# A change to a kernel

A Trainium2 kernel in Tile. Each change is traced through the code before it is run; then its result is given, and at the end why.

## The inputs

From the reference program:

~~~python
D_MODEL = 1024
BATCH = 1
SEQ = 2048
DEPTH = 2
CTX_LEN = 256
GRID_W = 64
INNER = D_MODEL
HEAD_DIM = 64
A_WIDTH = INNER // 2
B_WIDTH = INNER - A_WIDTH
B_HEADS = B_WIDTH // HEAD_DIM
B_KV_HEADS = B_HEADS // 4
KV_WIDTH = B_KV_HEADS * HEAD_DIM
CONV_WIDTH = 31
Q_BLOCK = 128
ROPE_THETA = 10000.0
C_WIDTH = INNER // 2
C_GROUPS = 4
C_GROUP_DIM = C_WIDTH // C_GROUPS
D_WIDTH = INNER - C_WIDTH
D_HEADS = D_WIDTH // HEAD_DIM
NA_ROWS = 8
NA_COLS = 16
EPS = 1e-6
NEG_INF = -1e30
N_AB = (DEPTH + 1) // 2
N_CD = DEPTH // 2
AB_Q_OFF = 2 * A_WIDTH
AB_K_OFF = AB_Q_OFF + B_WIDTH
AB_V_OFF = AB_K_OFF + KV_WIDTH
AB_Z_OFF = AB_V_OFF + KV_WIDTH
AB_IN = AB_Z_OFF + INNER
CD_Q_OFF = C_WIDTH
CD_K_OFF = CD_Q_OFF + D_WIDTH
CD_V_OFF = CD_K_OFF + D_WIDTH
CD_Z_OFF = CD_V_OFF + D_WIDTH
CD_IN = CD_Z_OFF + INNER
kernel_name = "hybrid_prefix_dit_conv_gqa_fnet_natten"
_drawn_inputs = setup_inputs
def setup_inputs(seed: int = 0) -> dict:
    key = jax.random.key(seed)
    ks = iter(jax.random.split(key, 32))
    nrm = lambda shape, s: jax.random.normal(next(ks), shape, jnp.float32) * s
    gain = lambda shape: 1.0 + nrm(shape, 0.05)
    return {
        "x": nrm((BATCH, SEQ, D_MODEL), 1.0),
        "c": nrm((BATCH, D_MODEL), 1.0),
        "ctx": nrm((BATCH, CTX_LEN, D_MODEL), 1.0),
        "c_ctx": nrm((D_MODEL,), 1.0),
        "ab_w_ada": nrm((N_AB, D_MODEL, 3 * D_MODEL), 0.5 * D_MODEL ** -0.5),
        "ab_b_ada": nrm((N_AB, 3 * D_MODEL), 0.01),
        "ab_norm_g": gain((N_AB, D_MODEL)),
        "ab_w_in": nrm((N_AB, D_MODEL, AB_IN), D_MODEL ** -0.5),
        "ab_conv_w": nrm((N_AB, CONV_WIDTH, A_WIDTH), CONV_WIDTH ** -0.5),
        "ab_conv_b": nrm((N_AB, A_WIDTH), 0.01),
        "ab_ln_g": gain((N_AB, A_WIDTH)),
        "ab_ln_b": nrm((N_AB, A_WIDTH), 0.01),
        "ab_q_norm_g": gain((N_AB, HEAD_DIM)),
        "ab_k_norm_g": gain((N_AB, HEAD_DIM)),
        "ab_w_out": nrm((N_AB, INNER, D_MODEL), INNER ** -0.5),
        "cd_w_ada": nrm((N_CD, D_MODEL, 3 * D_MODEL), 0.5 * D_MODEL ** -0.5),
        "cd_b_ada": nrm((N_CD, 3 * D_MODEL), 0.01),
        "cd_norm_g": gain((N_CD, D_MODEL)),
        "cd_w_in": nrm((N_CD, D_MODEL, CD_IN), D_MODEL ** -0.5),
        "cd_w_fourier": nrm((N_CD, C_GROUPS, C_GROUP_DIM, C_GROUP_DIM), C_GROUP_DIM ** -0.5),
        "cd_rpb": nrm((N_CD, D_HEADS, 2 * NA_ROWS - 1, 2 * NA_COLS - 1), 0.1),
        "cd_w_out": nrm((N_CD, INNER, D_MODEL), INNER ** -0.5),
        "final_norm_g": gain((D_MODEL,)),
    }
def setup_inputs(seed=0):
    import zlib
    import numpy as np
    out = dict(_drawn_inputs(seed))
    spreads = {}
    factors = {'ctx': 4.538,
     'ab_b_ada': 8.0,
     'ab_norm_g': 8.0,
     'ab_conv_b': 8.0,
     'ab_ln_g': 8.0,
     'ab_ln_b': 8.0,
     'ab_q_norm_g': 8.0,
     'ab_k_norm_g': 8.0,
     'cd_b_ada': 8.0,
     'cd_norm_g': 7.412,
     'cd_rpb': 8.0}
    for name, (base, spread) in spreads.items():
        noise = np.random.default_rng([zlib.crc32(name.encode()), seed]).standard_normal(out[name].shape)
        drawn = base * np.exp(spread * noise) if base else spread * noise
        out[name] = __import__('jax').numpy.asarray(drawn.astype(out[name].dtype))
    for name, factor in factors.items():
        out[name] = (out[name] * factor).astype(out[name].dtype)
    return out
~~~

## The kernel

This version passes the check below. Parts that the changes do not touch are left out, as marked.

~~~python
import itertools
import math
from contextlib import ExitStack
import numpy as np
import concourse.bass as bass
import concourse.tile as tile
from concourse import mybir
from concourse.masks import make_identity
F32 = mybir.dt.float32
F32R = mybir.dt.float32r
BF16 = mybir.dt.bfloat16
AF = mybir.ActivationFunctionType
ALU = mybir.AluOpType
AX = mybir.AxisListType
PSUM = bass.MemoryType.PSUM
DRAM = bass.MemoryType.DRAM
P = 128
D = 1024
KT = D // P
S = 2048
L = 256
T = S + L
NT = T // P
EPS = 1e-6
BIG = 1e30
HEADS = 8
CONV = 31
HALO = CONV // 2
def rope_table():
    t = np.arange(S)
    nf = 16
    inv = 10000.0 ** (-np.arange(nf, dtype=np.float64) / nf)
# ... lines 33 to 49 left out
class Stream:
    def __init__(self):
        self.exps, self.small, self.norms, self.products, self.now = [], [], [], [], 0
    def later(self, queue, f, steps):
        queue.append((self.now + steps, f))
    def due(self, queue, n=1, wait=True):
        for _ in range(n):
            if queue and (queue[0][0] <= self.now or not wait):
# ... lines 58 to 65 left out
class Build:
    def __init__(self, tc, ins, out, dbg=None, upto=99):
        self.tc, self.nc, self.I, self.O = tc, tc.nc, ins, out
        self.dbg = dbg or {}
        self.upto = upto
    def pool(self, es, name, bufs=1, space=None, side=None):
        kw = {"space": space} if space is not None else {}
        if side is not None:
            kw["side"] = side
        if space is not DRAM:
            kw["reuse_waits"] = "tile"
        return es.enter_context(self.tc.tile_pool(name=name, bufs=bufs, **kw))
# ... lines 78 to 113 left out
    def dram(self, name, shape, dtype=F32):
        return self.dp.tile(shape, dtype, name=name)
    def setup(self):
# ... lines 117 to 123 left out
        self.ones = cp.tile([P, P], F32, name="ones")
# ... lines 125 to 133 left out
        self.v_d = self.dram("v_d", [NT, P, P])
        self.conv_d = self.dram("conv_d", [4, P, T])
        self.gz_d = self.dram("gz_d", [KT, P, T])
        self.yb_d = self.dram("yb_d", [4, P, T])
        self.x1_d = [self.dram(f"x1_{i}", [P, D]) for i in range(NT)]
        self.f_d = [self.dram(f"f{g}", [P, S]) for g in range(4)]
        self.q2_d = [self.dram(f"q2_{m}", [2, P, S]) for m in range(4)]
        self.k2_d = [self.dram(f"k2_{m}", [2, P, T]) for m in range(4)]
        self.v2_d = self.dram("v2_d", [T, HEADS, P])
        self.gz2_d = self.dram("gz2_d", [KT, P, S])
        self.yc_d = [self.dram(f"yc{g}", [P, S]) for g in range(4)]
        self.yd_d = [self.dram(f"yd{g}", [P, S]) for g in range(4)]
        self.gate_d = [self.dram(f"gate{a}", [2, D]) for a in range(2)]
        self.pat_d = self.dram("pat_d", [9, HEADS, P, 512])
        self.w_d = [self.dram(f"w_d{i}", [2, 2, P, 1024]) for i in range(11)]
# ... lines 149 to 152 left out
    def conditions(self, sp, pp, tag):
        nc, cp, I = self.nc, self.cp, self.I
        rows = sp.tile([16, P], F32, name="rows", tag="tab")
        nc.sync.dma_start(rows[0:8], I["c"][0].rearrange("(k p) -> k p", p=P))
        nc.sync.dma_start(rows[8:16], I["c_ctx"].rearrange("(k p) -> k p", p=P))
        th = sp.tile([16, P], F32, name="th", tag="tab")
        nc.scalar.activation(th[:], rows[:], AF.Tanh, scale=0.5)
        nc.vector.scalar_tensor_tensor(out=th[:], in0=th[:], scalar=1.0, in1=rows[:], op0=ALU.add, op1=ALU.mult)
        nc.vector.tensor_scalar(out=th[:], in0=th[:], scalar1=0.5, scalar2=None, op0=ALU.mult)
        pt = pp.tile([P, 512], F32, name="pt", tag=tag)
        nc.tensor.transpose(pt[:, :16], th[:], self.ident[:16, :16])
        src = pt[:, :16].rearrange("p (c k) -> p k c", c=2)
        self.cs = cp.tile([P, KT, 32], F32, name="cs")
        nc.vector.memset(self.cs[:], 0.0)
        nc.vector.tensor_copy(self.cs[:, :, 0:2], src)
        self.sel = cp.tile([P, 2], F32, name="sel")
        nc.vector.tensor_reduce(
            out=self.sel[:], in_=self.ident[:].rearrange("p (g r) -> p r g", g=4)[:, 0:2], axis=AX.X, op=ALU.add
        )
        self.mod = []
        for layer in range(2):
# ... lines 174 to 178 left out
            for i in range(2):
# ... lines 180 to 183 left out
                bias.append(t)
            nc.vector.scalar_tensor_tensor(
                out=bias[1][:], in0=bias[1][:], scalar=1.0, in1=gc[:], op0=ALU.add, op1=ALU.mult
            )
            self.mod.append((sh, sc, gc, bias))
    def adaln(self, layer, j, raw, psum, mo, brow=None):
        nc, I = self.nc, self.I
        w = I["cd_w_ada" if layer else "ab_w_ada"][0]
        sh, sc, gc, bias = self.mod[layer]
        for kh in range(2):
            nc.sync.dma_start(
                raw[kh], w[kh * 512 : kh * 512 + 512, j * 256 : j * 256 + 256].rearrange("(k p) n -> p k n", p=P)
            )
        if j >= 8:
            b = self.I["cd_b_ada" if layer else "ab_b_ada"]
            nc.sync.dma_start(brow, b[0:1, j * 256 : j * 256 + 256].broadcast_to((2, 256)))
        yield 1
        bank = psum()
        ps, pt = bank[:, 0:256], bank[:, 256:512]
        for kh in range(2):
            for g in range(4):
                nc.tensor.matmul(
                    ps[32 * g : 32 * g + 32], self.cs[:, kh * 4 + g], raw[kh][:, g], start=kh == 0, stop=kh == 1
                )
        yield 1
        nc.scalar.activation(mo, ps, AF.Copy)
        yield 1
        if j >= 8:
            nc.tensor.matmul(pt[0:2], self.sel[:], mo, start=True, stop=True)
            yield 1
            nc.vector.tensor_tensor(out=mo[0:2], in0=pt[0:2], in1=brow, op=ALU.add)
            nc.sync.dma_start(self.gate_d[layer][:, (j - 8) * 256 : (j - 7) * 256], mo[0:2])
        else:
            for i in range(2):
                nc.tensor.matmul(
                    pt[:, 2 * i : 2 * i + 2], mo[:, i * P : (i + 1) * P], self.sel[:], start=True, stop=True
                )
            yield 1
            cols = slice(2 * (j % 4), 2 * (j % 4) + 2)
            wide = lambda t: t[:, cols].unsqueeze(2).broadcast_to((P, 2, 2))
            dst = (sh, sc)[j // 4][:, cols]
            src = pt[:, 0:4].rearrange("p (k c) -> p k c", c=2)
            if j >= 4:
                nc.vector.tensor_tensor(out=dst, in0=src, in1=wide(gc), op=ALU.mult)
                src = dst
            nc.vector.tensor_tensor(out=dst, in0=src, in1=wide(bias[j // 4]), op=ALU.add)
    W0 = [0, 8, 24, 32]
    QUADS = [(0, 3), (1, 5), (3, 7), (5, 8)]
    def patterns(self, sp):
        nc, I = self.nc, self.I
        rp = sp.tile([120, 31], F32, name="rp")
        nc.sync.dma_start(rp[:], I["cd_rpb"][0].rearrange("h r c -> (h r) c"))
        nc.vector.tensor_scalar(out=rp[:], in0=rp[:], scalar1=-1.0, scalar2=None, op0=ALU.mult)
        big = sp.tile([P, 512], F32, name="big")
        nc.gpsimd.memset(big[:], BIG)
        t_d = self.dram("toep", [3, 16, 120, 32])
        put = lambda o, i: self.tc.keep_in_program_order(nc.sync.dma_start(o, i))
        yield 1
        for kind, t in ((0, 0), (1, 1), (2, 3)):
            for a in range(4):
                put(
                    t_d[kind, 4 * a : 4 * a + 4].rearrange("w h c -> h w c"),
                    big[:120, :128].rearrange("p (w c) -> p w c", w=4),
                )
            for wq in range(16):
                w = 16 * t + wq
                c0 = min(max(w - 8, 0), 48)
                put(
                    t_d[kind, wq, :, c0 - self.W0[t] : c0 - self.W0[t] + 16], rp[:, c0 - w + 15 : c0 - w + 31]
                )
                if wq % 4 == 3:
                    yield 1
        for rk, i in ((0, 0), (1, 1), (2, 3)):
            base = 4 * self.QUADS[i][0]
            for kind in range(3):
                for h in range(HEADS):
                    put(self.pat_d[rk * 3 + kind, h], big[:])
                    if h % 4 == 3:
                        yield 1
                for r in range(8):
                    row = 8 * i + r
# ... lines 265 to 282 left out
        for src in sources:
# ... lines 284 to 287 left out
    def prep_scale(self, pools, xs):
        nc = self.nc
        jp, sp = pools[1:3]
        for xt in xs:
            jk = jp.tile([P, D], BF16, name="jk", tag="jk")
            st = sp.tile([P, 4], F32, name="st", tag="st")
# ... lines 294 to 306 left out
    def prep_tiles(self, hp, n, name):
        return [hp.tile([P, KT, n * P], F32R, name=f"{a}_{name}", tag=a) for a in ("hi", "lo")]
    def prep_steps(self, pools, layer, xs, conds, hl, eng=None):
        nc = self.nc
        eng = eng or nc.gpsimd
        tp, pp = pools[4:]
# ... lines 313 to 321 left out
        for k in range(KT):
            pt = pp.tile([P, 512], F32, name="ptr", tag="ptr")
# ... lines 324 to 371 left out
    def mm_channel(self, ps, w, h, c, cols, ks=range(KT)):
# ... lines 373 to 389 left out
    def split(self, hi, lo, src, eng=None):
# ... lines 391 to 393 left out
    def ab_proj(self):
        nc, I, cp = self.nc, self.I, self.cp
# ... lines 396 to 399 left out
        with ExitStack() as es:
            up = self.pool(es, "up", 4)
            accp = self.pool(es, "accp", 2)
            sp = self.pool(es, "sp", 4)
            hp = self.pool(es, "hp", 3)
            rp = self.pool(es, "rp", 2)
# ... lines 406 to 411 left out
            tp = self.pool(er, "tp", 3, side="right")
            gp = self.pool(er, "gp", 6, side="right")
            qp = self.pool(er, "qp", 3, side="right")
# ... lines 415 to 426 left out
            taps, late = [], []
            def small():
                rows = zp.tile([CONV, 512], F32, name="cwrows", tag="tz")
                nc.sync.dma_start(rows[:], I["ab_conv_w"][0])
                for c in range(4):
                    pt = pt_p.tile([P, 512], F32, name="cwt", tag="ptr")
# ... lines 433 to 459 left out
            def conv(u, ch, half):
# ... lines 461 to 467 left out
                for tap in range(1, CONV):
                    ins = nc.vector.scalar_tensor_tensor(
# ... lines 470 to 479 left out
            def norm_block(b):
                src = [self.x_tile(i) for i in range(3 * b, 3 * b + 3)]
# ... lines 482 to 517 left out
            def ada_tiles():
                quarter = lambda t: t.rearrange("p (k n) -> p k n", n=256)
                big = [
                    hp.tile([P, KT, 384], F32, name="adaraw", tag=("hi", "lo")[i % 2])[:].rearrange("p k n -> p (k n)")
# ... lines 522 to 532 left out
            tiles, raw_u = ada_tiles()
# ... lines 534 to 552 left out
            first = steps(0)
# ... lines 554 to 595 left out
            for half in range(2):
                blocks = range(3 * half, 3 * half + 3)
                for ti, (kind, j) in enumerate(tasks):
# ... lines 599 to 603 left out
                    nk, nj = tasks[(ti + 1) % 11]
# ... lines 605 to 608 left out
                    if kind in "guz":
# ... lines 610 to 618 left out
                        last = half == 0 and ti == len(tasks) - 1
# ... lines 620 to 655 left out
    def qk(self, qp, q2, q3, sp, pt_p, rope_d, ps, tt, kind, j, nh):
        nc = self.nc
        cols = nh * 64
# ... lines 659 to 663 left out
        st = sp.tile([P, 12], F32, name="qst", tag="qst")
# ... lines 665 to 672 left out
        t1 = qp.tile([P, 4, 64], F32, name="t1", tag="t1")
        nc.gpsimd.tensor_tensor(
            out=t1[:, :nh], in0=raw[:, :nh], in1=tab[:, 0:1].broadcast_to((P, nh, 64)), op=ALU.mult
        )
        pair = lambda a: a.rearrange("p h (i a) -> p h i a", a=2)
        nc.gpsimd.tensor_tensor(
            out=pair(sq[:, :nh]), in0=pair(raw[:, :nh])[:, :, :, ::-1],
            in1=pair(tab[:, 1:2]).broadcast_to((P, nh, 32, 2)), op=ALU.mult,
        )
        nc.vector.tensor_tensor(out=t1[:, :nh], in0=t1[:, :nh], in1=sq[:, :nh], op=ALU.add)
        hl = q3.tile([P, 4, 2, 64], F32R, name="hl", tag="hl")
        if kind == "q":
            nc.scalar.activation(hl[:, :, 0], t1[:], AF.Copy)
            nc.vector.tensor_tensor(out=hl[:, :, 1], in0=t1[:], in1=hl[:, :, 0].bitcast(F32), op=ALU.subtract)
        else:
            nc.scalar.activation(hl[:, 0], t1[:, :2], AF.Copy)
            nc.vector.tensor_tensor(out=hl[:, 1], in0=t1[:, :2], in1=hl[:, 0].bitcast(F32), op=ALU.subtract)
        if kind == "kv":
            vv = q2.tile([P, P], F32, name="vv", tag="vv")
            nc.scalar.activation(vv[:], ps[:, 128:256], AF.Copy)
            nc.scalar.dma_start(self.v_d[tt], vv[:])
        yield 1
        pt = pt_p.tile([P, 4, P], F32R, name="ptr", tag="ptr")
        n = 4 if kind == "q" else 2
        for h in range(n):
            nc.tensor.transpose(pt[:, h], hl[:, h].rearrange("p a d -> p (a d)"), self.identr[:])
        sg = q2.tile([P, 4, P], F32, name="sg", tag="sg")
        nc.scalar.activation(sg[:, :n], pt[:, :n].bitcast(F32), AF.Copy)
        ts = slice(tt * P, (tt + 1) * P)
        if kind == "q":
# ... lines 703 to 706 left out
    def load_kv(self):
        nc = self.nc
        self.kv_es = ExitStack()
        kp = self.pool(self.kv_es, "kp", 1, side="right")
        self.kt = []
        for kv in range(2):
            rows = slice(kv * 64, kv * 64 + 64)
            hi = kp.tile([P, T], F32R, name=f"k{kv}h")
            lo = kp.tile([65, T], F32R, name=f"k{kv}l")
# ... lines 716 to 718 left out
            nc.vector.tensor_copy(
                lo[64:65].rearrange("p (a n) -> p a n", n=P),
                self.ones[64:65].unsqueeze(1).broadcast_to((1, NT, P)),
            )
            self.kt.append((hi, lo))
        self.vt = kp.tile([P, NT, P], F32, name="vt")
        nc.sync.dma_start(self.vt[:], self.v_d[:].rearrange("i p n -> p i n"))
    def ab_attention(self):
        nc = self.nc
        with ExitStack() as es:
            kt, vt = self.kt, self.vt
            self.out_es = ExitStack()
            self.wo = self.pool(self.out_es, "wo", 1)
            self.wout = [self.wo.tile([P, KT, 512], F32R, name=f"wout0{a}") for a in range(2)]
            self.chp = {n: self.pool(self.out_es, "ch" + n, b) for n, b in (("y", 4), ("g", 1), ("cv", 2), ("sq", 1), ("yb", 1), ("sm", 2))}
            es.enter_context(self.kv_es)
# ... lines 735 to 745 stand in the diff
            ps_m = self.pool(es, "psm", 2, PSUM)
# ... lines 747 to 761 stand in the diff
            def at(step, order, f):
                events.setdefault(step, []).append((order, len(events.get(step, ())), f))
            state = {}
            def load_q(i):
                b, hp = units[i]
                qs = qp.tile([P, 2, 256], F32R, name="q", tag="q")
                for j in range(2):
                    nc.sync.dma_start(qs[:, j].bitcast(F32), self.qs_d[2 * hp + j][:, b * 256 : b * 256 + 256])
                st = sp.tile([P, 4, 4], F32, name="ast", tag="ast")
                state[i] = {"q": qs, "st": st}
            def load_high(i):
                b, hp = units[i]
                qm = state[i]["qm"] = mp.tile([65, 2, 256], F32R, name="qm", tag="qm")
                for j in range(2):
                    nc.sync.dma_start(qm[0:64, j].bitcast(F32), self.qs_d[2 * hp + j][0:64, b * 256 : b * 256 + 256])
            def chunk(i, c):
                b, hp = units[i]
                s = state[i]
                ps = ps_m.tile([P, 1024], F32, name="m", tag="m")
                key = kt[hp // 2][0]
                if b and c < 8:
                    parts = [(c // 2, c % 2 * 1024 + x * 512, 512) for x in range(2)]
                else:
                    parts = [(qt, 2048 if b else 0, 256) for qt in range(4)]
                for x, (qt, a, n) in enumerate(parts):
                    lhs = s["q"][:, qt // 2, (qt % 2) * P : (qt % 2) * P + P]
                    nc.tensor.matmul(ps[:, x * n : x * n + n], lhs, key[:, a : a + n], start=True, stop=True)
                if len(parts) == 2:
                    nc.vector.tensor_reduce(
                        out=s["st"][:, c // 2, c % 2 : c % 2 + 1], in_=ps[:], axis=AX.X, op=ALU.min
                    )
                else:
                    nc.vector.tensor_reduce(
                        out=s["st"][:, :, 2 if b else 3], in_=ps[:].rearrange("p (q n) -> p q n", q=4), axis=AX.X, op=ALU.min
                    )
            def shift_row(i):
                s = state[i]
                st = s["st"]
                if units[i][0]:
                    nc.vector.tensor_reduce(out=st[:, :, 3:4], in_=st[:, :, 0:3], axis=AX.X, op=ALU.min)
                row = sp.tile([P, 4], F32R, name="sr", tag="sr")
                nc.vector.tensor_scalar(out=row[:], in0=st[:, :, 3], scalar1=-1.0, scalar2=None, op0=ALU.mult)
                for qt in range(4):
                    to = s["qm"][64:65, qt // 2, (qt % 2) * P : (qt % 2) * P + P].bitcast(F32)
                    nc.sync.dma_start(to.rearrange("o (n f) -> o n f", f=1), row[:, qt : qt + 1].bitcast(F32))
            def score(i, k):
                b, hp = units[i]
                s = state[i]
                ps = ps_s.tile([P, 512], F32, name="s", tag="s")
                for x, key in (("q", 0), ("qm", 1)):
                    nc.tensor.matmul(
                        ps[:], kt[hp // 2][key][:, k * P : k * P + P], s[x][:].rearrange("p j n -> p (j n)"),
                        start=key == 0, stop=key == 1,
                    )
# ... lines 816 to 838 stand in the diff
                    s["accd" if k == 0 else "accp"] = s["pr"][k]
                    return
                dve = by_dve(i)
                mine, eng, name = (dve, nc.vector, "accd") if k in dve else ([x for x in range(NT) if x not in dve], nc.gpsimd, "accp")
                x = mine.index(k)
                if x == 0:
                    return
                if x == 1:
                    s[name] = ap.tile([P, 512], F32, name=name, tag=name)
                first_in = s["pr"][mine[0]] if x == 1 else s[name]
# ... lines 849 to 882 stand in the diff
            def fold(i):
                s = state[i]
                y = s["y"] = yp.tile([P, 256], F32, name="yb", tag="yb")
                nc.scalar.activation(y[0:64], s["o"][64:128, 0:256], AF.Copy)
                nc.scalar.activation(y[64:128], s["o"][0:64, 256:512], AF.Copy)
            def store(i):
                b, hp = units[i]
                s = state.pop(i)
                y, o = s["y"], s["o"]
                nc.gpsimd.tensor_tensor(out=y[0:64], in0=y[0:64], in1=o[0:64, 0:256], op=ALU.add)
                nc.gpsimd.tensor_tensor(out=y[64:128], in0=y[64:128], in1=o[64:128, 256:512], op=ALU.add)
                nc.sync.dma_start(self.yb_d[hp, :, b * 256 : b * 256 + 256], y[:])
            bind = lambda f, *a: lambda: f(*a)
# ... lines 896 to 920 stand in the diff
            chains = [itertools.chain(self.out_norm(pt_of, b), self.out_gate(b)) for b in range(2)]
            self.normed, self.chained = {}, {}
            parts = []
            ada = []
            for layer, j in [(0, j) for j in range(8, 12)] + [(1, j) for j in range(12)]:
                ada.append((layer, j))
            slots = itertools.cycle("yyyyg")
            def ada_part(layer, j):
                t = self.chain_tile(next(slots), 2048, "adaraw")
                raw = [t[:, kh * 1024 : kh * 1024 + 1024].rearrange("p (k n) -> p k n", k=4) for kh in range(2)]
                brow = abr.tile([2, 256], F32, name="brow", tag="brow")[:] if j >= 8 else None
                f = self.adaln(layer, j, raw, pt_of, self.chain_tile("sm", 1028, "mo")[:, 0:256], brow)
                next(f)
                return f
            def extra(s):
                if s >= 24 and s % 8 == 0:
                    next(pats, None)
                n, r = divmod(s - ADA0, ADA1)
                if r == 0 and 0 <= n < len(ada):
                    ada[n] = ada_part(*ada[n])
                n, r = divmod(s - ADA0 - ADA2, ADA1)
                if r < 4 and 0 <= n < len(ada):
                    next(ada[n], None)
                k, r = divmod(s - 420, 18)
                if r == 0 and 0 <= k < KT:
                    parts.append(self.load_wout_part(self.wout_raw(wor), self.I["ab_w_out"][0], k, 0, nc.vector))
# ... lines 947 to 961 left out
            for f in [pats] + chains + parts:
                for _ in f:
                    pass
    def load_wout_part(self, raw, w, k, n, eng):
        ins = self.nc.sync.dma_start(raw, w[k * P : (k + 1) * P, n * 512 : n * 512 + 512])
        if n == 0:
            self.tc.keep_in_program_order(ins)
        yield 1
# ... lines 970 to 973 left out
    def mm_out(self, ps, yh, yl, n, cols, order):
        nc = self.nc
        wh, wl = self.wout[2 * n : 2 * n + 2]
        for k in order:
            nc.tensor.matmul(ps, yh[:, k, cols], wh[:, k], start=k == order[0], stop=False)
            nc.tensor.matmul(ps, yh[:, k, cols], wl[:, k], start=False, stop=False)
            nc.tensor.matmul(ps, yl[:, k, cols], wh[:, k], start=False, stop=k == order[-1])
    def chain_tile(self, tag, n, name, dtype=F32):
        return self.chp[tag].tile([P, n], dtype, name=name, tag=tag)
    def out_norm(self, psum, b):
        nc = self.nc
        lg = self.lg
        bs = slice(b * 256, b * 256 + 256)
        cv, sq = (self.chain_tile(n, 1024, n)[:].rearrange("p (c t) -> p c t", c=4) for n in ("cv", "sq"))
# ... lines 988 to 990 left out
        st = te[:, 1024:1028]
        nc.sync.dma_start(cv, self.conv_d[:, :, bs].rearrange("c p t -> p c t"))
        yield 1
# ... lines 994 to 1022 left out
        pr = psum()
# ... lines 1024 to 1062 left out
        nc, I = self.nc, self.I
# ... lines 1064 to 1127 left out
    def cd_proj(self):
        nc, I = self.nc, self.I
        w = I["cd_w_in"][0]
        with ExitStack() as es:
            er = es.enter_context(ExitStack())
            xp, jp, sp, _, tp = self.cd_pools
            hp = {0: self.pool(es, "chp0", 1), 2: self.pool(es, "chp2", 1)}
            rp = self.pool(es, "crp", 2)
# ... lines 1136 to 1151 left out
            for half in range(2):
                for ti, (kind, j) in enumerate(tasks):
# ... lines 1154 to 1164 left out
                    if kind == "v":
                        for b in blocks:
                            for i in range(2 if b == "c" else 4):
# ... lines 1168 to 1171 left out
                                src = ps[:, :256].rearrange("p (h d) -> p h d", h=4)
# ... lines 1173 to 1184 left out
                    for c, b in order:
# ... lines 1186 to 1199 left out
                        else:
                            hl = op.tile([P, 2, 512], F32R, name="khl", tag="khl")
                            hi, lo, src = hl[:, 0, :n], hl[:, 1, :n], ps[:, :n]
                            if kind == "q":
                                hi, lo = (a.rearrange("p (t r c) -> p r t c", t=4, r=8) for a in (hi, lo))
                                src = src.rearrange("p (r t c) -> p r t c", t=4, r=8)
                            self.split(hi, lo, src)
                            if kind == "q":
                                dst = self.q2_d[m][:, :, b * 512 : b * 512 + 512]
                            else:
                                o = 0 if b == "c" else 256 + b * 512
                                dst = self.k2_d[m][:, :, o : o + n]
                            nc.sync.dma_start(dst.rearrange("a p t -> p a t"), hl[:, :, :n].bitcast(F32))
    def fourier_early(self, psum):
        nc, I = self.nc, self.I
        self.f_es = es = ExitStack()
        tp = self.f_tmp = self.pool(es, "ftmp", 1, side="right")
# ... lines 1217 to 1236 left out
    def fold(self, g, gp, psum):
        nc = self.nc
        tp, ep = self.f_tmp, self.f_ep
# ... lines 1240 to 1292 left out
    def fourier(self):
        nc = self.nc
        with ExitStack() as es:
            es.enter_context(self.f_es)
            rp = self.pool(es, "frp", 3)
# ... lines 1298 to 1313 left out
    def dft(self, g, ps_y, ap, yp):
# ... lines 1315 to 1317 left out
        for q in range(4):
            ps = ps_y.tile([P, 512], F32, name="py", tag="py")
# ... lines 1320 to 1334 left out
            sums.append(ps)
        y = yp.tile([P, S], F32, name="yf", tag="yf")
# ... lines 1337 to 1339 left out
        nc.vector.tensor_tensor(out=even[:, 513:1024][:, ::-1], in0=ca[:, 1:], in1=sa[:, 1:], op=ALU.add)
        nc.vector.tensor_copy(y[:, 1024:1025], edge[:, 1:2])
        nc.vector.tensor_tensor(out=odd[:, 0:512], in0=co, in1=so, op=ALU.subtract)
        nc.vector.tensor_tensor(out=odd[:, 512:1024][:, ::-1], in0=co, in1=so, op=ALU.add)
        nc.scalar.dma_start(self.yc_d[g][:], y[:])
    def natten(self):
        nc = self.nc
        with ExitStack() as es:
# ... lines 1348 to 1350 left out
            kp = [None, self.pool(self.n_es, "nk1", 1, side="right")]
            kp[0] = self.pool(even, "nk0", 1, side="right")
            prp = self.pool(es, "nprob", 16)
            vp = self.pool(es, "nvp", 3)
            tp = self.pool(es, "npt", 6)
            wor = self.pool(es, "nwor", 4)
            y2p = self.pool(es, "ny2", 3)
            sp = self.pool(es, "nsp", 20)
            bias = ExitStack()
            bp = self.pool(bias, "nbp", 1)
            ps_s = self.pool(es, "nps", 2, PSUM)
            ps_t = self.pool(es, "npst", 3, PSUM)
            ps_a = self.pool(es, "npsa", 1, PSUM)
            LAG, TO_EXP, TO_SUM, OFF = 5, 3, 2, 2
            kind_of = [0, 1, 1, 2]
            units = [(h, t) for h in range(HEADS) for t in range(4)]
            jobs = [[("c", kk)] for kk in range(2)] + [[1, 2], [3, 4], [5, 6], [0, 7]]
            users = {0: (0, 1), 1: (0, 2), 2: (0, 2), 3: (1, 3), 4: (1, 3), 5: (2, 4), 6: (2, 4), 7: (3, 4)}
            q = Stream()
            pats = []
            for i in range(3):
                p = bp.tile([P, 3, 768], F32, name=f"pat{i}")
# ... lines 1373 to 1403 stand in the diff
                    vc = kp[h % 2].tile([P, 2, P], F32R, name="nvc", tag="nvc")
                    nc.sync.dma_start(vc[:].bitcast(F32), self.v2_d[0:256, h].rearrange("(i p) d -> p i d", p=P))
                    ctxs[h] = vc
                v = vp.tile([P, 8, P], F32R, name="nv", tag="nv")
                vx = self.v2_d[256:, h].rearrange("(q r c) d -> r c q d", r=4, c=64)
                for r in range(4):
                    nc.sync.dma_start(v[r * 32 : r * 32 + 32].bitcast(F32), vx[r, self.W0[t] : self.W0[t] + 32])
                vals[u] = v
            def following(u):
                n = units.index(u) + 1
                return units[n] if n < len(units) else None
            def scores(u):
                h, t = u
                if u == units[0]:
# ... lines 1418 to 1421 left out
                for i in range(4):
                    pr = prp.tile([P, 768], F32, name="npr", tag="npr")
                    probs[u].append(pr)
                    left[id(pr)] = 1
                    yield (lambda i=i, pr=pr: score(h, t, i, pr))
            def score(h, t, i, pr):
                qt, ks = heads[h]
                qa, qb = self.QUADS[i]
                n = (qb - qa) * 128
                ps = ps_s.tile([P, 1024], F32, name="ns", tag="ns")
                lhs = qt[:, i * 512 + t * P : i * 512 + t * P + P]
                for a in range(2):
                    nc.tensor.matmul(ps[:, 256:512], lhs, ks[a][:, 0:256], start=a == 0, stop=a == 1)
                for a in range(2):
                    win = ks[a][:, 256:].rearrange("p (r c) -> p r c", c=64)
# ... lines 1437 to 1440 left out
                st = sp.tile([P, 4], F32, name="nst", tag="nst")
                n += 256
                pat = pats[kind_of[t]]
                def evict():
                    nc.vector.tensor_tensor_reduce(
                        out=pr[:, :n], in0=ps[:, 256 : 256 + n], in1=pat[:, kind_of[i], :n],
                        scale=1.0, scalar=3e38, op0=ALU.add, op1=ALU.min, accum_out=st[:, 0:1],
                    )
                    q.later(q.exps, expo, TO_EXP)
                def expo():
                    nc.scalar.activation(
                        pr[:, :n], pr[:, :n], AF.Exp, bias=st[:, 0:1], scale=-1.0, accum_out=st[:, 1:2]
                    )
                    q.later(q.small, normalise, TO_SUM)
                def normalise():
                    left[id(pr)] = 0
                    nc.vector.reciprocal(st[:, 2:3], st[:, 1:2])
                    nc.gpsimd.tensor_scalar(
                        out=pr[:, :n], in0=pr[:, :n], scalar1=st[:, 2:3], scalar2=1.0, op0=ALU.mult, op1=ALU.mult
# ... lines 1460 to 1471 left out
            def transposes(prs, ji, u):
                h, t = u
                vc, v = ctxs[h], vals[u]
                pt = ps_t.tile([P, 512], F32, name="npt", tag="npt")
# ... lines 1476 to 1496 left out
            def multiply(hi, lo, mms, ji, u):
                if ji == 0:
                    cur["av"] = ps_a.tile([P, 512], F32, name="nav", tag="nav")
                av = cur["av"]
                end = ji == len(jobs) - 1
                for mi, (vv, a, b, dst) in enumerate(mms):
                    d = av[:, dst : dst + b - a]
                    nc.tensor.matmul(d, vv, hi[:, a:b], start=ji == 0, stop=False)
                    nc.tensor.matmul(d, vv, lo[:, a:b], start=False, stop=end and mi == len(mms) - 1)
                if not end:
                    return
                h, t = u
                del vals[u]
                m = h // 2
                if m not in youts:
                    youts[m] = yp.tile([P, S], F32, name="yd", tag="yd")
                y = youts[m]
                a, o = (slice(0, 64), slice(64, 128)) if h % 2 == 0 else (slice(64, 128), slice(0, 64))
                dst = y[a].rearrange("p (r c) -> p r c", c=64)[:, :, t * 16 : t * 16 + 16]
                y2 = y2p.tile([P, 512], F32, name="ny2", tag="ny2")
                y3 = y2p.tile([P, 512], F32, name="ny3", tag="ny3")
                nc.scalar.activation(y2[:], av[:], AF.Copy)
                nc.sync.dma_start(y3[a], y2[o])
                def add():
                    nc.gpsimd.tensor_tensor(
                        out=dst, in0=y2[a].rearrange("p (r c) -> p r c", c=16),
                        in1=y3[a].rearrange("p (r c) -> p r c", c=16), op=ALU.add,
                    )
                    if h % 2 == 1 and t == 3:
                        nc.sync.dma_start(self.yd_d[m][:], y[:])
                q.later(q.norms, add, 10)
# ... lines 1528 to 1530 left out
            def first_block():
                bias.close()
                qp = self.pool(self.n_es, "nq0", 1, side="right")
                y = qp.tile([P, KT, 256], F32, name="y0")
                yh, yl = (qp.tile([P, KT, 256], F32R, name=f"y0{a}") for a in "hl")
                gz = yl[:].bitcast(F32)
                self.first = y, yh, yl
# ... lines 1538 to 1542 left out
                for _ in range(Q1):
                    yield
                for k in range(7):
                    nc.gpsimd.tensor_tensor(out=y[:, k], in0=y[:, k], in1=gz[:, k], op=ALU.mult)
                    if k % 2 == 1 or k == 6:
                        yield
                        ks = slice(k & 6, k + 1)
                        nc.scalar.activation(yh[:, ks], y[:, ks], AF.Copy)
                        yield
                        nc.vector.tensor_tensor(
                            out=yl[:, ks], in0=y[:, ks], in1=yh[:, ks].bitcast(F32), op=ALU.subtract
                        )
            def extra(i, j):
                if (i, j) == (28, 5):
                    even.close()
# ... lines 1558 to 1563 stand in the diff
                    next(f)
                    parts.append((now + WO2, f))
                for f in [f for d, f in parts if d == now]:
                    next(f, None)
                if now == Q0:
                    parts.extend((Q0 + d, f) for f in [first_block()] for d in range(20))
                    next(parts[-1][1])
            self.stream(q, units, scores, [4] * len(units), steps, transposes, multiply, LAG, OFF, True, extra)
            for _, f in parts:
                next(f, None)
            self.last_y = youts[3]
    def stream(self, q, units, scores, counts, steps, transposes, multiply, lag, off, gap, extra=None):
# ... lines 1576 to 1578 left out
        with self.tc.manual_schedule(engines=engines):
            chunks = (f for u in units for f in scores(u))
# ... lines 1581 to 1585 left out
            for i, u in enumerate(units):
                vs = steps(u)
                n = len(vs)
                for j, v in enumerate(vs):
# ... lines 1590 to 1595 left out
                    else:
                        while len(q.products) > lag:
                            last = q.products[0]
                            multiply(*q.products.pop(0))
                            if gap and last[3] == 5:
# ... lines 1601 to 1606 left out
            while q.products:
                multiply(*q.products.pop(0))
            q.due(q.norms, 9, False)
    def cd_out(self):
        nc, I = self.nc, self.I
        with ExitStack() as es:
# ... lines 1613 to 1615 left out
            sp = self.pool(es, "qsp", 4)
# ... lines 1617 to 1648 left out
            for b in range(8):
# ... lines 1650 to 1653 left out
                for i, n in pairs:
# ... lines 1655 to 1667 left out
                    st = sp.tile([P, 4], F32, name="qst2", tag="qst2")
# ... lines 1669 to 1701 left out
~~~

## The check

Each version is built for the chip and then run in the instruction-level simulator with its race detector on. The run must end, and the outputs must be finite and agree with the reference within bounds. A version can fail by a data race, a semaphore race, a deadlock, NaN or inf, wrong values, a read of memory that it has not written, or a refusal by the build. The simulator fills memory that was never written with NaN and refuses most reads of bytes that still belong to an earlier tile. Tile gives a tile its slot at its first write; tiles of one tag take their slots in the order in which the code first writes them, while other ready work may be reordered; a deadlock over slots is found when the kernel is built.

## Change 1, to the kernel above

~~~diff
--- before.py
+++ after.py
@@ -735,11 +735,11 @@
             qp = self.pool(es, "aq", 4)
             mp = self.pool(es, "aqm", 3)
             patp = self.pool(es, "apat", 1)
-            tp = self.pool(es, "apt", 9)
+            tp = self.pool(es, "apt", 8)
             abr = self.pool(es, "abr", 2)
             ap = self.pool(es, "aacc", 2)
-            op = self.pool(es, "aout", 3)
-            rp = self.pool(es, "asum", 1)
+            op = self.pool(es, "aout", 4)
+            rp = self.pool(es, "asum", 2)
             yp = self.pool(es, "ayp", 2)
             wor = self.pool(es, "wor", 2)
             sp = self.pool(es, "asp", 4)
@@ -747,15 +747,13 @@
             ps_s = self.pool(es, "pss", 2, PSUM)
             ps_a = self.pool(es, "psa", 1, PSUM)
             ps_c = self.pool(es, "psc", 1, PSUM)
-            self.inv_d = [self.dram(f"inv{a}", [1, 512]) for a in range(2)]
-            AHEAD, LAG, SUM, RATE = 7, 3, 2, 2
+            self.inv_d = [self.dram(f"inv{a}", [1, 512]) for a in range(4)]
+            AHEAD, SUM, RATE, GROUP = 7, 1, 2, 6
             TAIL = 6
             CH0, CH1, CH2 = 220, 6, 376
-            ADA0, ADA1, ADA2 = -8, 8, 26
-            CHAIN = (3, 7, 8, 11, 17, 19, 20)
-            units = [(b, hp) for kv in range(2) for b in range(1, 9) for hp in (2 * kv, 2 * kv + 1)]
-            for hp in range(4):
-                units.insert(4 * hp, (0, hp))
+            ADA0, ADA1, ADA2 = 4, 8, 26
+            units = [(0, hp) for hp in range(4)]
+            units += [(b, hp) for kv in range(2) for b in range(1, 9) for hp in (2 * kv, 2 * kv + 1)]
             tiles = [NT if b else 2 for b, _ in units]
             first = [sum(tiles[:i]) for i in range(len(units))]
             events = {}
@@ -816,23 +814,24 @@
                 pr = tp.tile([P, 512], F32, name="pr", tag="pr")
                 nc.scalar.activation(pr[:], ps[:], AF.Exp, scale=-1.0)
                 s.setdefault("pr", {})[k] = pr
-            def multiply(i, k):
+            def multiply(i, first_k, n):
                 b, hp = units[i]
                 s = state[i]
-                if k == 1:
+                if first_k == 0:
                     s["av"] = ps_a.tile([P, 512], F32, name="av", tag="av")
                 kv = hp // 2
-                for x in range(2):
+                for k in range(first_k, first_k + n):
+                    x = k % 2
                     nc.tensor.matmul(
-                        s["av"][x * 64 : x * 64 + 64], vt[:, k - 1 + x, kv * 64 : kv * 64 + 64], s["pr"][k - 1 + x][:],
-                        start=k == 1, stop=k == tiles[i] - 1,
+                        s["av"][x * 64 : x * 64 + 64], vt[:, k, kv * 64 : kv * 64 + 64], s["pr"][k][:],
+                        start=k < 2, stop=k >= tiles[i] - 2,
                     )
             def unload(i):
                 s = state[i]
                 s["o"] = op.tile([P, 512], F32, name="o", tag="o")
                 nc.scalar.activation(s["o"][:], s["av"][:], AF.Copy)
             def by_dve(i):
-                return [2, 4, 8, 10, 14, 16, 17] if i < len(units) - 1 else list(range(TAIL, NT))
+                return [4, 5, 10, 11, 15, 16, 17] if i < len(units) - 1 else list(range(TAIL, NT))
             def add(i, k):
                 s = state[i]
                 if tiles[i] == 2:
@@ -849,34 +848,24 @@
                 eng.tensor_tensor(out=s[name][:], in0=first_in[:], in1=s["pr"][k][:], op=ALU.add)
             def total(i):
                 s = state[i]
-                pt = s["tot"] = ps_s.tile([P, 512], F32, name="s", tag="s")
+                pt = ps_m.tile([P, 1024], F32, name="m", tag="m")
                 if i == len(units) - 1:
                     for x in ("accp", "accd"):
-                        nc.tensor.matmul(pt[:], self.ones[:], s[x][:], start=x == "accp", stop=x == "accd")
+                        nc.tensor.matmul(pt[:, 0:512], self.ones[:], s[x][:], start=x == "accp", stop=x == "accd")
                     s["r"] = rp.tile([P, 512], F32, name="r", tag="r")
-                    nc.vector.reciprocal(s["r"][:], pt[:])
+                    nc.vector.reciprocal(s["r"][:], pt[:, 0:512])
                     return
-                for x, name in enumerate(("accd", "accp")):
-                    nc.tensor.matmul(pt[x * 64 : x * 64 + 64], self.ones[:, 0:64], s[name][:], start=True, stop=True)
-            def spread(i):
-                s = state[i]
-                if "r" in s:
-                    return
-                row = rp.tile([65, 512], F32, name="srow", tag="srow")
-                nc.scalar.activation(row[:], s["tot"][0:65], AF.Copy)
-                s["rc"] = sp.tile([P, 2, 4], F32, name="rc", tag="rc")
-                for x in range(2):
-                    nc.sync.dma_start(s["rc"][:, x], row[64 * x : 64 * x + 1].rearrange("o (p f) -> o p f", f=4))
-            def invert(i):
-                s = state[i]
-                if "r" in s:
-                    return
-                rc = s["rc"]
-                nc.vector.tensor_tensor(out=rc[:, 0], in0=rc[:, 0], in1=rc[:, 1], op=ALU.add)
-                nc.vector.reciprocal(rc[:, 0], rc[:, 0])
-                nc.sync.dma_start(self.inv_d[i % 2].rearrange("o (p f) -> (o p) f", f=4), rc[:, 0])
+                for f in range(4):
+                    for x in ("accp", "accd"):
+                        nc.tensor.matmul(
+                            pt[:, f : f + 1], s[x][:, f * P : f * P + P], self.ones[:, 0:1], start=x == "accp", stop=x == "accd"
+                        )
+                rc = sp.tile([P, 4], F32, name="rc", tag="rc")
+                nc.vector.reciprocal(rc[:], pt[:, 0:4])
+                inv = self.inv_d[i % 4]
+                nc.sync.dma_start(inv.rearrange("o (f p) -> (o p) f", p=P), rc[:])
                 s["r"] = rp.tile([P, 512], F32, name="r", tag="r")
-                nc.sync.dma_start(s["r"][:], self.inv_d[i % 2][:].broadcast_to((P, 512)))
+                nc.sync.dma_start(s["r"][:], inv[:].broadcast_to((P, 512)))
             def divide(i):
                 s = state[i]
                 nc.gpsimd.tensor_tensor(out=s["o"][:], in0=s["o"][:], in1=s["r"][:], op=ALU.mult)
@@ -896,25 +885,38 @@
             time = float("inf")
             for i in reversed(range(len(units))):
                 n = 9 if units[i][0] else 1
-                time = min(time - RATE, first[i] - AHEAD)
-                last = time
-                for x in reversed(range(n)):
-                    begin = time = last - RATE * (n - 1 - x)
-                    at(time, 4, bind(chunk, i, x))
-                at(begin - 3, 0, bind(load_q, i))
-                at(last - 2, 0, bind(load_high, i))
-                at(last, 5, bind(shift_row, i))
+                if i < 4:
+                    when = [i - 4]
+                elif i == 4:
+                    when = [max(x - 1, 0) for x in range(9)]
+                elif i == 5:
+                    when = [9 + x * 5 // 4 for x in range(9)]
+                else:
+                    when = [first[i] - AHEAD - RATE * (8 - x) for x in range(9)]
+                for x in range(n):
+                    at(when[x], 4, bind(chunk, i, x))
+                at(when[0] - (3 if i != 4 else 6), 0, bind(load_q, i))
+                at(when[-1] - 2, 0, bind(load_high, i))
+                at(when[-1], 5.5, bind(shift_row, i))
             for i, n in enumerate(tiles):
                 for k in range(n):
                     s = first[i] + k
                     at(s, 2, bind(score, i, k))
-                    if k % 2 == 1:
-                        at(s + LAG, 3, bind(multiply, i, k))
-                    at(s + SUM, 6, bind(add, i, k))
+                    end = min(k // GROUP * GROUP + GROUP, n)
+                    if k == end - 1:
+                        at(s, 5, bind(multiply, i, k // GROUP * GROUP, end - k // GROUP * GROUP))
+                    late = k in by_dve(i) and i < len(units) - 1
+                    at(first[i] + end - 1 if late else s + SUM, 6, bind(add, i, k))
                 e = first[i] + n - 1
-                ds = CHAIN if i < len(units) - 1 else (3, 4, 4, 4, 8, 9, 10)
-                for d, f in zip(ds, (unload, total, spread, invert, divide, fold, store)):
-                    at(e + d, 7, bind(f, i))
+                at(e + 1, 9, bind(unload, i))
+                if i < 4:
+                    ds = (3, 10, 15, 16)
+                elif i < len(units) - 1:
+                    ds = (8, 15, 18, 19)
+                else:
+                    ds = (2, 3, 4, 5)
+                for d, f in zip(ds, (total, divide, fold, store)):
+                    at(e + d, 3 if f is total else 9, bind(f, i))
             pats = self.patterns(patp)
             pt_of = lambda: ps_c.tile([P, 512], F32, name="pc", tag="pc")
             steps = sum(tiles)
@@ -1373,31 +1375,40 @@
                 nc.gpsimd.memset(p[:, :, 0:256], 0.0)
                 pats.append(p)
             heads, vals, ctxs, probs, youts, left = {}, {}, {}, {}, {}, {}
+            def load(first, dst, src):
+                ins = nc.sync.dma_start(dst, src)
+                if first:
+                    self.tc.keep_in_program_order(ins)
+            def load_head(h, whole):
+                m, r0 = h // 2, (h % 2) * 64
+                qt = kp[h % 2].tile([P, S], F32R, name="nq", tag="nq")
+                ks = [kp[h % 2].tile([P, T], F32R, name=f"nk{a}", tag=f"nk{a}") for a in range(2)]
+                heads[h] = (qt, ks)
+                for a in range(2):
+                    load(whole, qt[64 * a : 64 * a + 64].bitcast(F32), self.q2_d[m][a, r0 : r0 + 64])
+                for a in range(2):
+                    for r in range(2 if whole else 1):
+                        load(whole, ks[a][64 * r : 64 * r + 64].bitcast(F32), self.k2_d[m][a, r0 : r0 + 64])
+            PIECE = T // 6
+            def double(h, x):
+                a, i = divmod(x, 6)
+                k = heads[h][1][a]
+                cols = slice(i * PIECE, i * PIECE + PIECE)
+                nc.gpsimd.tensor_copy(k[64:128, cols], k[0:64, cols])
             def load_keys(u):
                 h, t = u
                 first = u in units[:5]
-                def load(dst, src):
-                    ins = nc.sync.dma_start(dst, src)
-                    if first:
-                        self.tc.keep_in_program_order(ins)
-                m, r0 = h // 2, (h % 2) * 64
-                if t == 0:
-                    qt = kp[h % 2].tile([P, S], F32R, name="nq", tag="nq")
-                    load(qt[0:64].bitcast(F32), self.q2_d[m][0, r0 : r0 + 64])
-                    load(qt[64:128].bitcast(F32), self.q2_d[m][1, r0 : r0 + 64])
-                    ks = []
-                    for a in range(2):
-                        k = kp[h % 2].tile([P, T], F32R, name=f"nk{a}", tag=f"nk{a}")
-                        for r in range(2):
-                            load(k[r * 64 : r * 64 + 64].bitcast(F32), self.k2_d[m][a, r0 : r0 + 64])
-                        ks.append(k)
-                    heads[h] = (qt, ks)
+                if u == units[0]:
+                    load_head(0, True)
                 if t != 2:
                     kind = kind_of[t]
-                    load(
-                        pats[kind][:, :, 256:768],
-                        self.pat_d[:, h].rearrange("(r k) p c -> k p r c", k=3)[kind],
-                    )
+                    pat = self.pat_d[:, h].rearrange("(r k) p c -> k p r c", k=3)[kind]
+                    load(first, pats[kind][:, ::2, 256:640], pat[:, ::2, 0:384])
+                    load(first, pats[kind][:, 1, 256:768], pat[:, 1])
+                if h == 0 and t == 2:
+                    load_head(1, True)
+                elif h and t == 0 and h + 1 < HEADS:
+                    load_head(h + 1, False)
             def load_values(u):
                 h, t = u
                 if t == 0:
@@ -1558,6 +1569,9 @@
                     wo = self.pool(self.n_es, "nwo", 1, side="right")
                     self.wout = [wo.tile([P, KT, 512], F32R, name=f"wout2{a}") for a in range(2)]
                 now = 6 * i + j
+                h, x = divmod(now + 4, 24)
+                if 1 <= h < HEADS - 1 and x < 12:
+                    double(h + 1, x)
                 k, r = divmod(now - WO0, WO1)
                 if r == 0 and 0 <= k < KT:
                     f = self.load_wout_part(self.wout_raw(wor), self.I["cd_w_out"][0], k, 0, nc.vector)
~~~

### Trace

1. Hunks in order.
 - Pools: `apt` 9→8, `aout` 3→4, `asum` 1→2. `aq` stays at 4 and `aqm` at 3.
 - Constants: `inv_d` 2→4; `GROUP = 6`, `SUM = 1`, `ADA0 = 4`; the four context units `(0, hp)` move to the front of `units`.
 - `multiply`: six keys per call, PSUM tag `av`.
 - `by_dve`: new list.
 - `total`: moves from tag `s` to tag `m`, with sums as columns; `spread` and `invert` go, and so does tag `srow`.
 - Events: new `when` lists for `chunk`, `load_q`, `load_high`, `shift_row`, and new orders for the rest.
 - `natten`: `load_head`, `double`, narrower pattern loads, and a call to `double` in `extra`.

2. `multiply` flags. For an 18-tile unit the calls come at k = 5, 11 and 17, covering 0–5, 6–11 and 12–17. Keys 0 and 1 carry `start=k < 2`, one per 64-partition half; keys 16 and 17 carry stop. The halves are different quadrants, so neither start clears the other's bits, as the Trainium skill's PSUM page has it (bits are cleared per bank × quadrants written). With two tiles, `end = min(6, 2) = 2`, one call at k = 1, both keys start and stop. This is sound.

3. `pr` slots, eight. Key 0 is written at step 0 of its unit and last read by `multiply` at step 5; the tile eight writes later comes at step 8. Late adds for 4, 5, 10, 11 and 15–17 fall on steps 5, 11 and 17 with order 6. For `accd`, key 4 returns at x = 0 and key 5 takes `s["pr"][mine[0]]`, still held. For context units, `accd` and `accp` are `pr[0]` and `pr[1]`, held until `total` at e+3. Unit 3 has e = 7, so its tiles of steps 6 and 7 are held to step 10, when 8, 9 and 10 are also live: five of eight. Enough.

4. `total`. `pt[:, f : f + 1]` takes `s[x][:, f*P : f*P+P]` as stationary and a ones column as moving, giving [128, 1] column sums. Four groups share a bank, but each finishes before the next start, and a start clears bits, not data. `rc[p, f]` goes to `inv` index f·128 + p through "(f p)", and the broadcast read restores the column order. PSUM is 2×2 + 2 + 1 + 1 = 8 banks. SBUF: `apt` −2 KiB, `aout` +2 KiB, `r` +2 KiB, `srow` −2 KiB, so no growth.

5. `r` slots, two. The DMA for unit 2's `r` (step 8) waits for `divide(0)` (step 11). That divide needs `r` of unit 0, issued at step 4, and GpSimd work before it needs `q4`, `qm4` and `q5`, all issued by step 7. No cycle arises here.

6. `q` slots, four. What is first written, and when? For i < 4, `when = [i - 4]`, so `load_q` stands at −7, −6, −5 and −4 for units 0–3. For i = 4, `when[0] = 0` and `at(when[0] - (3 if i != 4 else 6), 0, ...)` gives −6. The building loop is reversed, so at step −6 unit 4 is registered before unit 1. Write order of tag `q`: q0, q4, q1, q2, q3. The fifth write, q3 at step −4, needs a slot released by one of the other four.

7. When is the first of them released? `q0` is read by `chunk(0)` at −4 and by `score(0, 0)` and `score(0, 1)` at steps 0 and 1, since `score` uses `s["q"]`. `q1` is read to step 3, `q2` to step 5, `q4` far later. So the earliest release is `score(0, 1)` at step 1. `chunk(3, 0)`, at step −1, is a TensorE matmul whose `lhs` is `s["q"]` of unit 3. In code order TensorE meets `chunk(3)` before `score(0, 1)`; `chunk(3)` waits for q3's load, the load waits for the slot, and the slot waits for `score(0, 1)`. That is a closed cycle if TensorE keeps code order.

8. Does a line break it? The loop that drains `events` is left out, so whether TensorE is held to code order there is not shown. The printed `stream` uses `manual_schedule(engines=engines)`, and `patterns`, which runs in this phase, pins its DMAs by `keep_in_program_order`. If TensorE were free to reorder, `score(0, 0)` and `score(0, 1)` depend on `q0`, `qm0`, the key tiles and their own PSUM tag, none of which needs `chunk(3)`, and could pass `chunk(3)`. In the old schedule context units were interleaved, so this burst of five loads did not occur.

9. `qm`, three slots: `load_high` for units 0–3 falls at −6, −5, −4, −3. The fourth waits for `score(0, 1)` too. Only `load_high(3)` and the `shift_row(3)` DMAs wait on it, and the DVE part writes `row` alone; no TensorE work before step 1 needs `qm3`. If sync kept code order, DMAs issued after `load_high(3)` would stall behind it, but the step-0 and step-1 scores need only unit 0's, already issued. This alone does not close a cycle.

10. `ast`, four slots, first written in `chunk`: `st0` is last read by `shift_row(0)` at −4, and `st4` is first written at step 0. Closed by the early read.

11. Later q loads: q5 at step 6, when q0–q2 are released (steps 1, 3, 5). q6 has first = 44, so its load is at 18. From there three are live at once. Only the start is tight.

12. `natten`. Kinds 0 and 2 use n = 384 + 256 = 640, matching `256:640`; kind 1 uses 768. `PIECE = 384` and 6·384 = 2304 = T. `double` reads `k[0:64]`, written by `load_head(h + 1, False)`, and writes `k[64:128]`; for head h+1 its 12 steps run from 24h − 4 to 24h + 7, before that head's scores. Whether `load_keys` for (h, 0) has run by 24h − 4 depends on lines left out. The copy is SBUF to SBUF on GpSimd, which is legal.

13. Weighing: arithmetic, flags and space hold. The fault met first is the fifth `q` tile against four slots in the prologue, a slot cycle that the build would find, provided TensorE follows code order, which the step-by-step event table points to without proving it. The forecast is a deadlock over slots of tag `q`.

Verdict before the run: it deadlocks (chance of passing: 36 in 100).

### Result

The version deadlocked.

~~~text
DeadlockException: Deadlock detected!
Tile q_7245 (needed by I-7246, InstDMACopy from kernel.py::767) is waiting for a slot of tag 'q' (without tag= or offset=, a tile's tag is its name) of pool 'aq' (bufs=4); all of that tag's slots are held by q_7223, q_7227, q_7231, q_7238.
Tile qm_7264 (needed by I-7265, InstDMACopy from kernel.py::774) is waiting for a slot of tag 'qm' (without tag= or offset=, a tile's tag is its name) of pool 'aqm' (bufs=3); all of that tag's slots are held by qm_7235, qm_7242, qm_7249.
Tile brow_7645 (needed by I-7649, InstDMACopy from kernel.py::199) is waiting for a slot of tag 'brow' (without tag= or offset=, a tile's tag is its name) of pool 'abr' (bufs=2); all of that tag's slots are held by brow_7377, brow_7524.
Tile adaraw_7971 (needed by I-7973, InstDMACopy from kernel.py::194) is waiting for a slot of tag 'y' of pool 'chy' (bufs=4); all of that tag's slots are held by adaraw_7376, adaraw_7523, adaraw_7644, adaraw_7737.
Tile adaraw_8417 (needed by I-8419, InstDMACopy from kernel.py::194) is waiting for a slot of tag 'g' of pool 'chg' (bufs=1); all of that tag's slots are held by adaraw_7856.
Tile cv_14728 (needed by I-14731, InstDMACopy from kernel.py::994) is waiting for a slot of tag 'cv' (without tag= or offset=, a tile's tag is its name) of pool 'chcv' (bufs=2); all of that tag's slots are held by cv_10338, cv_12214.
If the tiles on a line above must be live at the same time, raise bufs= for their tag or give some of them another tag.
  line 1712, in kernel: with tile.TileContext(nc, schedule_with_timeline_sim=True) as tc:
~~~

## Trying a fix

Steps 6 and 7 found it: the message's `q_7245` is unit 3's tile, the fifth against `bufs=4` of pool `aq`. The prologue needs five slots before `score(0, 1)`. Taking one from `apt` leaves the new schedule and the space total unchanged.

~~~diff
--- before.py
+++ after.py
@@ -733,8 +733,8 @@
             self.chp = {n: self.pool(self.out_es, "ch" + n, b) for n, b in (("y", 4), ("g", 1), ("cv", 2), ("sq", 1), ("yb", 1), ("sm", 2))}
             es.enter_context(self.kv_es)
-            qp = self.pool(es, "aq", 4)
+            qp = self.pool(es, "aq", 5)
             mp = self.pool(es, "aqm", 3)
             patp = self.pool(es, "apat", 1)
-            tp = self.pool(es, "apt", 8)
+            tp = self.pool(es, "apt", 7)
             abr = self.pool(es, "abr", 2)
             ap = self.pool(es, "aacc", 2)
~~~

With five slots `chunk(3, 0)` gets its tile without waiting for a score. The fourth `qm` waits only for `score(0, 1)`, which is no longer held up by that chunk. Seven `pr` slots suffice: `multiply` at step 5 frees key 0 before step 7, and context pairs go at e+3. Both tiles take 2 KiB, so the total is unchanged. The left-out event loop and the `natten` part could still hide a second fault. Chance of passing: 76 in 100.

The patched version passed the check.

The run confirms that a fifth `q` slot removes the deadlock and that seven `pr` slots pass; it tested neither line alone, and nothing was run on a chip. The patch cures the fault for the check and adds no order at the `q` loads. It gives up one more `pr` tile of run-ahead. `aqm` at 3 needs no mending, since the fourth `qm` then gets its slot.

## Why change 1 failed

The deciding rule comes from the message and from Tile's slot allocation: tiles of one tag that must be live together may not outnumber `bufs`. Before the change, `units.insert(4 * hp, (0, hp))` kept the four context units apart, with three longer units between each two, so their loads did not bunch in the prologue. The drain loop is not printed, so the link through TensorE's code order stays likely.

On a chip. The build stops while the instructions are being ordered, so no program exists and nothing reaches a chip.

The trace in hindsight. Steps 6 and 7 decided it: the write order and the first release at step 1, after `chunk(3, 0)` at step −1, match the four holders and the waiter in the message. Step 8 rested on the left-out drain loop. The deadlock confirms that some code order held the scores back, and TensorE is the likely one. Step 9's doubt is settled: the `qm` wait appears in the message, yet the patched version keeps three slots. Step 9 did not note that `load_q(3)` (step −4, order 0) also precedes the `shift_row(0)` DMAs (order 5.5), which would be a second link only if sync kept code order. The message's lines for `brow`, `adaraw` and `cv` are no separate shortage: the patch leaves their slot counts as they were, and the version passed. No second fault showed.

To carry over. When loads are moved ahead into a prologue, list the tag's first writes in issue order. Compare the tiles live before the first release with `bufs`, and check whether work that needs the next tile is placed before that release.
